# A change to a kernel

A Trainium2 kernel in raw Bass. Each change is traced through the code before it is run; then its result is given, and at the end why.

## The inputs

From the reference program:

~~~python
D_MODEL = 1024
BATCH = 1
SEQ = 512
DEPTH = 2
DEC_BATCH = 8
DEC_SEQ = 16
PAST_LEN = 1024
CHUNK = 64
N_HEADS = 16
HEAD_DIM = D_MODEL // N_HEADS
SB_BLOCK = 128
POOL_WINDOWS = (2, 4, 8, 16)
N_POOL_GROUPS = len(POOL_WINDOWS)
POOL_GROUP = D_MODEL // N_POOL_GROUPS
POOL_MAX = max(POOL_WINDOWS)
D_FF = ((8 * D_MODEL // 3 + 255) // 256) * 256
PLE_DIM = 256
N_POOL = (DEPTH + 1) // 2
N_SB = DEPTH // 2
ALPHA = (2.0 * DEPTH) ** 0.25
BETA = (8.0 * DEPTH) ** -0.25
LN_EPS = 1e-5
SB_SCALE = 1.0 / math.sqrt(HEAD_DIM)
kernel_name = "streaming_pool_stickbreak_hybrid"
_drawn_inputs = setup_inputs
def setup_inputs(seed: int = 0) -> dict:
    key = jax.random.key(seed)
    ks = jax.random.split(key, 20)
    nrm = jax.random.normal
    f32 = jnp.float32
    return {
        "x_prompt": nrm(ks[0], (BATCH, SEQ, D_MODEL), f32),
        "x_sample": nrm(ks[1], (DEC_BATCH, DEC_SEQ, D_MODEL), f32),
        "cache_k": nrm(ks[2], (N_SB, DEC_BATCH, PAST_LEN, N_HEADS, HEAD_DIM), f32),
        "cache_v": nrm(ks[3], (N_SB, DEC_BATCH, PAST_LEN, N_HEADS, HEAD_DIM), f32),
        "state_pool": nrm(ks[4], (N_POOL, DEC_BATCH, POOL_MAX - 1, D_MODEL), f32),
        "p_prompt": nrm(ks[5], (DEPTH, BATCH, SEQ, PLE_DIM), f32),
        "p_sample": nrm(ks[6], (DEPTH, DEC_BATCH, DEC_SEQ, PLE_DIM), f32),
        "ln_g": 1.0 + 0.02 * nrm(ks[7], (DEPTH, 4, D_MODEL), f32),
        "ln_b": 0.02 * nrm(ks[8], (DEPTH, 4, D_MODEL), f32),
        "ffn_w1": nrm(ks[9], (DEPTH, 2, D_MODEL, D_FF), f32) * D_MODEL ** -0.5,
        "ffn_w3": nrm(ks[10], (DEPTH, 2, D_MODEL, D_FF), f32) * D_MODEL ** -0.5,
        "ffn_w2": nrm(ks[11], (DEPTH, 2, D_FF, D_MODEL), f32) * (D_FF ** -0.5 * BETA),
        "pool_w": nrm(ks[12], (N_POOL, N_POOL_GROUPS, POOL_GROUP, POOL_GROUP), f32) * (POOL_GROUP ** -0.5 * BETA),
        "pool_scale": 1.0 + 0.02 * nrm(ks[13], (N_POOL, D_MODEL), f32),
        "sb_w_in": nrm(ks[14], (N_SB, D_MODEL, 3 * D_MODEL), f32) * D_MODEL ** -0.5,
        "sb_w_out": nrm(ks[15], (N_SB, D_MODEL, D_MODEL), f32) * (D_MODEL ** -0.5 * BETA),
        "ple_w_gate": nrm(ks[16], (DEPTH, D_MODEL, D_MODEL), f32) * D_MODEL ** -0.5,
        "ple_b_gate": 0.02 * nrm(ks[17], (DEPTH, D_MODEL), f32),
        "ple_w_proj": nrm(ks[18], (DEPTH, PLE_DIM, D_MODEL), f32) * (PLE_DIM ** -0.5 * BETA),
    }
def setup_inputs(seed=0):
    import zlib
    import numpy as np
    out = dict(_drawn_inputs(seed))
    spreads = {}
    factors = {'pool_scale': 23.673, 'ple_b_gate': 27.28}
    for name, (base, spread) in spreads.items():
        noise = np.random.default_rng([zlib.crc32(name.encode()), seed]).standard_normal(out[name].shape)
        drawn = base * np.exp(spread * noise) if base else spread * noise
        out[name] = __import__('jax').numpy.asarray(drawn.astype(out[name].dtype))
    for name, factor in factors.items():
        out[name] = (out[name] * factor).astype(out[name].dtype)
    return out
~~~

## The kernel

This version passes the check below. Parts that the changes do not touch are left out, as marked.

~~~python
from contextlib import ExitStack
import concourse.bass as bass
from concourse import mybir
P = 128
D_MODEL = 1024
SEQ = 512
DEPTH = 2
DEC_BATCH = 8
DEC_SEQ = 16
PAST = 1024
HEADS = 16
HEAD_DIM = D_MODEL // HEADS
# ... lines 13 to 121 left out
    for st, before in zip(stages, [None] + stages[:-1]):
        st.part0, st.y0, st.gate0, st.norm0, st.free0, st.u0 = part, y, gate, norm, free, units
        st.prev = before
# ... lines 125 to 127 left out
        st.piece0 = piece
# ... lines 129 to 132 left out
        if st.kind in ("down", "out", "embed"):
# ... lines 134 to 151 left out
def streaming_trunk(nc, x_prompt, x_sample, cache_k, cache_v, state_pool, p_prompt, p_sample, ln_g, ln_b, ffn_w1,
# ... lines 153 to 163 left out
    with ExitStack() as ctx:
# ... lines 165 to 170 left out
        ident = sb("ident", [P, P])
# ... lines 172 to 183 left out
        at = {k: ctx.enter_context(nc.sbuf_tensor("region_" + k, [P, n // 4], F32)) for k, n in sizes.items()}
        used = dict.fromkeys(sizes, 0)
        def place(where, name, shape, dt=F32, start=None):
# ... lines 187 to 192 left out
            base = nc.lookup_mls(at[where].name).memorylocations[0].addr
            return nc.alloc_sbuf_tensor_at(name, shape, dt, offset=base + start)
# ... lines 195 to 239 left out
        const_step = sem("const_step")
        const_r = sem("const_r")
# ... lines 242 to 312 left out
        for st in stages:
# ... lines 314 to 377 left out
        for st in stages:
# ... lines 379 to 424 left out
        def attend(pe, split_of, feature_major, out_early):
# ... lines 426 to 439 left out
            def keys_to_tokens(i, key):
# ... lines 441 to 443 left out
                for t in range(PROMPT_TILES) if key[0] == "kt4" else (PROMPT_TILES,):
                    ins = pe.transpose(ps[:, bank, (t % 4) * P:(t % 4 + 1) * P], k_t[i % 2][:, t * P:(t + 1) * P], ident[:])
                ins.then_inc(aux_full, 1)
            def cached_keys(i, key):
# ... lines 448 to 451 left out
                for kb in range(SB):
                    ins = pe.transpose(ps[:, bank, kb * P:(kb + 1) * P], k_raw[:, sample % 2, j, kb, :], ident[:])
# ... lines 454 to 462 left out
            def transpose_past(i, key):
                pe.wait_ge(past_saved, i + 1)
                bank = event_bank((i, key))
                for g in range(2):
                    ins = pe.transpose(ps[:, bank, g * P:(1 + g) * P], o_past[:, g, :], ident[:])
# ... lines 468 to 500 left out
            def suffix(i, u):
# ... lines 502 to 515 left out
                else:
                    su = UNITS[u][1]
                    pe.wait_ge(w_rows_done, 4 * i + su + 1)
                    for kb in range(SB):
                        ins = pe.transpose(z[:, kb * P:(kb + 1) * P], relu_s[:, su % 2, kb * P:(kb + 1) * P], ident[:])
# ... lines 521 to 686 left out
            for t in range(PROMPT_TILES):
                sp.wait_ge(x_norm, last.norm0 + t + 1)
                sp.dma_start(y_prompt[0, t * P:(t + 1) * P, :], x[:, t, :]).then_inc(y_stored, 16)
            ys = y_sample.rearrange("b s d -> (b s) d")
            for dh in range(2):
                sp.wait_ge(last_half, dh + 1)
                half = slice(dh * DH, (dh + 1) * DH)
                sp.dma_start(ys[:, half], x[:, PROMPT_TILES, half]).then_inc(y_stored, 16)
            sp.wait_ge(y_stored, 16 * (TILES + 1))
        @block.gpsimd
        def _(pool):
            step = [0]
            def link(ins):
                step[0] += 1
                ins.then_inc(const_step, 1)
                pool.wait_ge(const_step, step[0])
            def load_gb(st):
                for dst, src in zip(gains(st), (ln_g, ln_b)):
                    row = src[st.layer, st.ln:st.ln + 1, :]
                    pool.dma_start(dst[:, :], row.broadcast_to([P, D_MODEL])).then_inc(rows_loaded(st)[0], 16)
            def load_p(layer):
                pool.dma_start(p_tok[:, 0:PROMPT_TILES, :],
                               p_prompt[layer, 0].rearrange("(t p) d -> p t d", p=P)).then_inc(p_loaded, 16)
                pool.dma_start(p_tok[:, PROMPT_TILES, :],
                               p_sample[layer].rearrange("b s d -> (b s) d")).then_inc(p_loaded, 16)
            def build_bands():
                nw = len(WINDOWS)
                steps = [0]
                def link(ins):
                    steps[0] += 1
                    ins.then_inc(band_step, 1)
                    pool.wait_ge(band_step, steps[0])
                def keep(view, base, pattern, slope):
                    return pool.affine_select(out=view, in_=view, compare_op=ALU.is_ge, fill=0.0, base=base,
                                              pattern=pattern, channel_multiplier=slope)
                for k, w in enumerate(WINDOWS):
                    pool.memset(band[:, k], 1.0 / w)
                    pool.memset(band_prev[:, k], 1.0 / w)
                    ins = pool.memset(band_state[:, k], 1.0 / w)
                link(ins)
                for t in range(PREV):
                    k = next(k for k, w in enumerate(WINDOWS) if w > t + 1)
                    ins = pool.memset(band[:, k:, 0, t:t + 1], 1.0 / (t + 1))
                link(ins)
                for k, w in enumerate(WINDOWS):
                    keep(band[:, k], 0, [[0, 3], [1, P]], -1)
                    keep(band_prev[:, k], w - 1 - P, [[-1, PREV + 1]], 1)
                    ins = keep(band_state[:, k], w - 1 - PREV, [[-PREV, DEC_BATCH], [-1, DEC_SEQ]], 1)
                link(ins)
                for k, w in enumerate(WINDOWS):
                    keep(band[:, k], w - 1, [[0, 3], [-1, P]], 1)
                    ins = keep(band_state[:, k], PREV - 1, [[PREV, DEC_BATCH], [0, DEC_SEQ]], -1)
                link(ins)
                for k in range(nw):
                    ins = keep(band[:, k, 2], 0, [[-DEC_SEQ, DEC_BATCH], [0, DEC_SEQ]], 1)
                link(ins)
                for k in range(nw):
                    for kind in range(3):
# ... lines 745 to 758 stand in the diff
                                    pattern=[[0, 3], [1, P]], channel_multiplier=-1))
            own = mask_f[:, 0, :].rearrange("p (b s) -> p b s", s=DEC_SEQ)
            link(pool.affine_select(out=own, in_=own, compare_op=ALU.is_ge, fill=MASKED, base=0,
                                    pattern=[[-DEC_SEQ, DEC_BATCH], [0, DEC_SEQ]], channel_multiplier=1))
            build_bands()
            pool.wait_ge(w_hi_done, 4)
            load_gb(norms[0])
            for st in stages:
                if st.kind == "pool":
                    pool.wait_ge(acc_full, st.y0)
                    pool.dma_start(state_t[:, :], state_pool[0].rearrange("b r d -> (b r) d")).then_inc(state_loaded, 16)
                    load_gb(st)
                    window = st.prev
                    pool.wait_ge(x_norm, window.norm0 + PROMPT_TILES)
                    pool.dma_start(new_pool_prompt[0, 0], x[P - PREV:P, PROMPT_TILES - 1, :]).then_inc(rows_stored, 16)
                    pool.wait_ge(x_norm, window.norm0 + TILES)
                    for n in range(DEC_BATCH):
                        lo = (n + 1) * DEC_SEQ - PREV
                        pool.dma_start(new_pool_sample[0, n], x[lo:lo + PREV, PROMPT_TILES, :]).then_inc(pool_stored, 16)
                    load_gb(norms[2])
                    pool.wait_ge(piece_full, window.piece_at(TILES - 1))
                    load_p(0)
                if st.kind == "embed":
                    pool.wait_ge(acc_full, st.y0)
                    pool.dma_start(gate_bias[:, :], ple_b_gate[st.layer:st.layer + 1, :].broadcast_to([P, D_MODEL])
                                   ).then_inc(bias_loaded, 16)
                    pool.wait_ge(x_norm, st.norm0)
                    load_gb(st)
                    if st.layer == 0:
                        pool.wait_ge(x_norm, st.norm0 + TILES)
                        load_gb(norms[4])
                if st.kind == "v":
                    pool.wait_ge(acc_full, st.y0)
                    pool.memset(q_blk0[:], 0.0).then_inc(q_blk_zero, 1)
                    pool.memset(q_blk1[:], 0.0).then_inc(q_blk_zero, 1)
                    for n in range(2 * TILES):
                        dh, t = divmod(n, TILES)
                        dst = v_out[:, t, dh * DH:(dh + 1) * DH] if t < PROMPT_TILES else vs_out[:, dh * DH:(dh + 1) * DH]
                        pool.wait_ge(v_done, n + 1)
                        pool.dma_start(dst.rearrange("p (c f) -> p c f", f=P), v_tok[:, 4 * dh:4 * dh + 4, t, :]
                                       ).then_inc(v_stored, 16)
                if st.kind == "attention":
                    def split_o(c):
                        if c == 0:
                            pe_past = event_at[PAIRS - 1, ("kB",)][0] + 1
                            pool.wait_ge(aux_full, pe_past)
                        pool.wait_ge(ot_dve, c + 1)
                        pool.wait_ge(*evacuated((c, ("past",))))
                        o = o_t[:, c].rearrange("p t n -> p (t n)")
                        pool.tensor_copy(xt_hi[:, c, :], o).then_inc(o_hi_done, 1)
                        pool.wait_ge(o_hi_done, c + 1)
                        pool.tensor_tensor(xt_lo[:, c, :], o, xt_hi[:, c, :].bitcast(F32),
                                           ALU.subtract).then_inc(o_lo_done, 1)
                    for i in range(PAIRS):
                        pool.wait_ge(*evacuated((i, ("kt4",))))
                        pool.wait_ge(*evacuated((i, ("kt1",))))
                        col = slice(i * P, (i + 1) * P)
                        pool.dma_start(k_out[:, :, col], k_tok[:, :, :]).then_inc(k_stored, 16)
# ... lines 817 to 842 left out
        def _(se):
            done = [0]
            def cvt_to(limit):
                while done[0] < min(limit, n_units):
                    u = done[0]
                    if u in pool_units:
                        se.wait_ge(w_scaled, pool_units.index(u) + 1)
                    else:
                        se.wait_ge(w_loaded[raw_slot(u)], load_count[u])
                    if slot_before[u] is not None:
                        se.wait_ge(*freed[slot_before[u]])
                    elif u == first_out + QK_SLOTS:
                        se.wait_ge(z_full, NU * PAIRS)
                    elif u == first_out + QK_SLOTS + 1:
                        se.wait_ge(s_full, NU * PAIRS - 2)
                    elif u >= first_out:
                        se.wait_ge(pv_done, NU * PAIRS)
                        se.wait_ge(k_stored, 32 * PAIRS)
                    se.activation(ring[:, slot_of(u), 0, 0:cols_in(u)], raw[:, raw_slot(u), 0:cols_in(u)],
                                  ACT.Copy).then_inc(w_hi_done, 1)
                    done[0] += 1
            def before_attention(st, limit):
                cvt_to(min(limit, first_qk) if st.u0 < v_stage.u0 and limit > first_qk else limit)
# ... lines 866 to 868 left out
            def hi(st, t):
                if st.then == "none":
                    return
                k = st.piece_at(t)
                bank = piece_bank(k)
                se.wait_ge(piece_full, k)
                se.activation(xt_hi[:, :, t * P:(t + 1) * P],
                              ps[:, bank:bank + 2, :].rearrange("p b (c t) -> p (b c) t", t=P), ACT.Copy).then_inc(piece_hi, 1)
# ... lines 877 to 902 left out
            def attend_act():
# ... lines 904 to 943 left out
                for name in OF_NEXT[0:4]:
                    evacuate_event((0, (name,)))
                    if name == "qB":
                        cvt_to(first_qk + QK_SLOTS + 1)
                turned(0, 0, 0)
                evacuate_event((0, ("kt4",)))
                for i in range(PAIRS):
# ... lines 951 to 963 left out
                    if follows:
                        cvt_to(first_qk + 2 * i + 4)
                    softplus_hi(i, 1)
                    if last:
                        cvt_to(first_out + 2)
                    if follows:
                        evacuate_event((i + 1, ("qA",)))
                    if i:
                        weights(g - 1)
                    exp_ln(g + 2)
                    turned(i, 1, 0)
                    weights(g)
                    exp_ln(g + 3)
                    turned(i, 1, 1)
                    weights(g + 1)
                    if i:
                        save_samples(i - 1)
                    sample_rows(i, 2)
                    exp_ln(g + 4)
                    softplus_hi(i, 3)
                    if follows:
                        evacuate_event((i + 1, ("qB",)))
                    softplus_hi(i, 4)
                    weights(g + 2)
                    weights(g + 3)
                    exp_ln(g + 5)
                    turned(i, 2, 0)
                    sample_rows(i, 5)
                    turned(i, 2, 1)
                    exp_ln(g + 6)
                    weights(g + 4)
                    exp_ln(g + 7)
                    softplus_hi(i, 6)
                    if follows:
                        cvt_to(first_qk + 2 * i + 5)
                    softplus_hi(i, 7)
                    if follows:
                        evacuate_event((i + 1, ("kA",)))
                    weights(g + 5)
                    turned(i, 3, 0)
                    exp_ln(g + 8)
                    weights(g + 6)
                    if follows:
                        evacuate_event((i + 1, ("kB",)))
                    turned(i, 3, 1)
                    sample_rows(i, 8)
                    weights(g + 7)
                    if follows:
                        turned(i + 1, 0, 0)
                    exp_ln(g + 9)
                    if last:
                        cvt_to(first_out + 3)
                    if follows:
                        evacuate_event((i + 1, ("kt4",)))
                weights(NU * PAIRS - 2)
                cvt_to(first_out + 4)
                save_prompt(PAIRS - 1)
                sample_rows(PAIRS - 1, 9)
                weights(NU * PAIRS - 1)
                save_samples(PAIRS - 1)
                split_o(PAIRS - 1)
# ... lines 1025 to 1032 stand in the diff
                        se.preload_act_table(ACT.Silu)
                    last_of = {}
                    for n, (p, i) in enumerate(st.order(), st.part0 + 1):
                        se.wait_ge(gate_full, n)
                        if p in last_of:
                            se.wait_ge(h_lo_done, last_of[p])
                        last_of[p] = n
                        se.activation(act[:, PART[p]], ps[:, 2 * ((n - 1) % 2), 0:PART[p].stop - PART[p].start],
                                      ACT.Silu).then_inc(act_done, 1)
                        first = st.head and n == st.part0 + 1
                        if first:
                            hi(prev, 3)
                        se.wait_ge(prod_done, n)
                        se.activation(h_hi[:, i, PART[p]], act[:, PART[p]], ACT.Copy).then_inc(h_hi_done, 1)
                        if first:
                            hi(prev, 4)
                            before_attention(st, st.u0 + 5)
                        if st.head and n == st.part0 + 2:
                            before_attention(st, st.u0 + RING)
                        if p == 1:
                            before_attention(st, st.u0 + 2 * i + 2 + RING)
                if st.kind in ("down", "out"):
                    m = st.per_dh
                    if st.kind == "out":
                        cvt_to(st.u0 + RING)
                    before_attention(st, st.u0 + m + RING)
                    if st.ln is None:
                        before_attention(st, st.u0 + 2 * m + RING)
                        continue
                    deviation(st, 0)
                    deviation(st, 1)
                    hi(st, 0)
                    deviation(st, 2)
                    hi(st, 1)
                    deviation(st, 3)
                    before_attention(st, st.u0 + m + RING + 2)
                    hi(st, 2)
                    before_attention(st, st.u0 + m + RING + 3)
                    deviation(st, 4)
                if st.kind == "embed":
                    def sigmoid(n):
                        se.wait_ge(e_bias, st.gate0 + n + 1)
                        se.activation(e_act[:, n % 2, :], e_act[:, n % 2, :], ACT.Sigmoid).then_inc(e_sig, 1)
                    se.preload_act_table(ACT.Sigmoid)
                    sigmoid(0)
                    hi(prev, 3)
                    sigmoid(1)
                    hi(prev, 4)
                    cvt_to(st.u0 + st.per_dh)
                    for c in range(PLE // P):
                        p_hi_of(st, c)
                    cvt_to(st.u0 + RING)
                    for n in range(2, TILES):
                        if n == 4:
                            cvt_to(st.u0 + RING + 2)
                        sigmoid(n)
                    cvt_to(st.u0 + st.per_dh + RING)
                    sigmoid(TILES)
                    for t in range(TILES):
                        if t == 3:
                            hi(st, t - 1)
                        deviation(st, t)
                        if t in (1, 2):
                            hi(st, t - 1)
                        if t < TILES - 1:
                            sigmoid(TILES + t + 1)
                        if t == 3:
                            cvt_to(st.u0 + st.per_dh + RING + 1)
                    cvt_to(st.u0 + st.per_dh + RING + 4)
                if st.kind == "pool":
                    cvt_to(st.u0 + 2 + 4)
                    hi(prev, 3)
                    deviation(st, 0)
                    hi(prev, 4)
                    deviation(st, 1)
                    hi(st, 0)
                    deviation(st, 2)
                    hi(st, 1)
                    hi(st, 2)
                    deviation(st, 3)
                    deviation(st, 4)
                if st.kind == "v":
                    for n in range(2 * TILES):
# ... lines 1116 to 1121 left out
                        if n < 2:
                            hi(prev, 3 + n)
                        if n == 1:
                            cvt_to(st.u0 + RING)
                        if n == 3:
                            cvt_to(st.u0 + 8)
                        if n == 5:
                            cvt_to(first_qk + QK_SLOTS)
# ... lines 1130 to 1132 left out
        def _(ve):
            step = [0]
            def link(ins):
                step[0] += 1
                ins.then_inc(dve_step, 1)
                ve.wait_ge(dve_step, step[0])
            done = [0]
            def cvt_to(limit):
                while done[0] < min(limit, n_units):
                    u = done[0]
                    n = cols_in(u)
                    if u in pool_units:
                        ve.wait_ge(scale_loaded, 16)
                        ve.wait_ge(w_loaded[raw_slot(u)], load_count[u])
                        ve.tensor_tensor(raw[:, raw_slot(u), :], raw[:, raw_slot(u), :], scale_row,
                                         ALU.mult).then_inc(w_scaled, 1)
                    ve.wait_ge(w_hi_done, u + 1)
                    ve.tensor_tensor(ring[:, slot_of(u), 1, 0:n], raw[:, raw_slot(u), 0:n],
                                     ring[:, slot_of(u), 0, 0:n].bitcast(F32), ALU.subtract).then_inc(w_split, 1)
                    done[0] += 1
            def before_attention(st, limit):
                cvt_to(min(limit, first_qk) if st.u0 < v_stage.u0 and limit > first_qk else limit)
            def statistics(t, dh):
                return ve.bn_stats(stats[:, t, 6 * dh:6 * dh + 6], x[:, t, dh * DH:(dh + 1) * DH])
            def moments(t, last_stats):
                link(last_stats)
# ... lines 1159 to 1185 left out
            def rescale(st, t):
                ve.wait_ge(std_done, st.norm0 + t + 1)
                link(ve.reciprocal(rstd[:, t:t + 1], std[:, t:t + 1]))
# ... lines 1189 to 1191 left out
            def rescale_last(st, t):
                ve.wait_ge(std_done, st.norm0 + t + 1)
                link(ve.reciprocal(rstd[:, t:t + 1], std[:, t:t + 1]))
# ... lines 1195 to 1245 left out
            def attend_dve():
# ... lines 1247 to 1289 left out
                    ve.tensor_tensor(xt_lo[:, c, :], o_t[:, c].rearrange("p t n -> p (t n)"), xt_hi[:, c, :].bitcast(F32),
                                     ALU.subtract).then_inc(last_lo_done, 1)
                def turned(i, su, half):
                    evacuate_event((i, ("kT", su, 2 * half + 1)))
                sample_queries(0)
                cvt_to(first_qk + QK_SLOTS + 1)
                turned(0, 0, 0)
                evacuate_event((0, ("kt1",)))
                for i in range(PAIRS):
                    g = NU * i
                    follows = i + 1 < PAIRS
                    last = not follows
                    neg_abs(g)
                    neg_abs(g + 1)
                    turned(i, 0, 1)
                    softplus(i, 0)
                    softplus(i, 1)
                    if follows:
                        cvt_to(first_qk + 2 * i + 4)
                    neg_abs(g + 2)
                    turned(i, 1, 0)
                    evacuate_event((i, ("tot",)))
                    neg_abs(g + 3)
                    sample_sums(i, 2)
                    if last:
                        cvt_to(first_out + 2)
                    neg_abs(g + 4)
                    turned(i, 1, 1)
                    softplus(i, 3)
                    softplus(i, 4)
                    if i:
                        evacuate_event((i - 1, ("past",)))
                    neg_abs(g + 5)
                    turned(i, 2, 0)
                    sample_sums(i, 5)
                    if follows:
                        sample_queries(i + 1)
                    neg_abs(g + 6)
                    neg_abs(g + 7)
                    turned(i, 2, 1)
                    softplus(i, 6)
                    softplus(i, 7)
                    if follows:
                        cvt_to(first_qk + 2 * i + 5)
                    neg_abs(g + 8)
                    turned(i, 3, 0)
                    if last:
                        turned(i, 3, 1)
                    sample_sums(i, 8)
                    if follows:
                        turned(i, 3, 1)
                    neg_abs(g + 9)
                    if follows:
                        turned(i + 1, 0, 0)
                    sample_sums(i, 9)
                    if follows:
                        evacuate_event((i + 1, ("kt1",)))
                    if last:
                        cvt_to(first_out + 3)
                cvt_to(first_out + 4)
                evacuate_event((PAIRS - 1, ("past",)))
                split_o(PAIRS - 1)
            ve.wait_ge(const_step, 5)
            ve.tensor_copy(ident_r[:], ident[:])
            ve.tensor_copy(neg_tri[:], tri_f[:])
            ve.tensor_copy(neg_ones[:], ones_f[:])
            ve.tensor_copy(mask_r[:], mask_f[:]).then_inc(const_r, 1)
            for st in stages:
                prev = st.prev
                if st.kind == "load":
                    for t in range(3):
                        low(st, t)
                    cvt_to(4)
                if st.kind == "gu":
                    if st.head:
                        low(prev, 3)
                    for n, (p, i) in enumerate(st.order(), st.part0 + 1):
                        ve.wait_ge(act_done, n)
                        ve.wait_ge(up_full, n)
                        ve.scalar_tensor_tensor(act[:, PART[p]], act[:, PART[p]], 0.5,
                                                ps[:, 2 * ((n - 1) % 2) + 1, 0:PART[p].stop - PART[p].start],
                                                ALU.mult, ALU.mult).then_inc(prod_done, 1)
                        if st.head and n == st.part0 + 1:
                            low(prev, 4)
                        ve.wait_ge(h_hi_done, n)
                        ve.tensor_tensor(h_lo[:, i, PART[p]], act[:, PART[p]], h_hi[:, i, PART[p]].bitcast(F32),
                                         ALU.subtract).then_inc(h_lo_done, 1)
                        if st.head and n == st.part0 + 1:
                            before_attention(st, st.u0 + 5)
                        if st.head and n == st.part0 + 2:
                            before_attention(st, st.u0 + RING)
                        if p == 1:
                            before_attention(st, st.u0 + 2 * i + 2 + RING)
                if st.kind in ("down", "out"):
                    m = st.per_dh
                    if st.kind == "out":
                        cvt_to(st.u0 + RING)
                    for n in range(4):
                        evacuate(st, n)
                    before_attention(st, st.u0 + m - 1 + RING)
                    evacuate(st, 4)
                    before_attention(st, st.u0 + m + RING)
                    if st.ln is None:
                        for n in range(5, 9):
                            evacuate(st, n)
                        before_attention(st, st.u0 + m + 3 + RING)
                        evacuate(st, 9)
                        before_attention(st, st.u0 + 2 * m + RING)
                        continue
                    for t in range(TILES):
                        evacuate(st, TILES + t)
                        normalise(st, t)
                        if t == 3:
                            before_attention(st, st.u0 + m + RING + (1 if st.kind == "out" else 2))
                        if 1 <= t <= 3:
                            low(st, t - 1)
                        if t == 3:
                            before_attention(st, st.u0 + m + RING + 3)
                if st.kind == "embed":
                    def add_bias(n):
                        dh = n // TILES
                        if n == 0:
                            ve.wait_ge(bias_loaded, 16 * (st.layer + 1))
                        ve.wait_ge(eg_full, st.gate0 + n + 1)
# ... lines 1414 to 1419 left out
                    cvt_to(st.u0 + st.per_dh)
# ... lines 1421 to 1426 left out
                    cvt_to(st.u0 + RING)
                    for n in range(TILES):
                        if n == 4:
                            cvt_to(st.u0 + RING + 2)
# ... lines 1431 to 1433 left out
                    cvt_to(st.u0 + st.per_dh + RING)
                    add_bias(TILES)
                    for t in range(TILES):
# ... lines 1437 to 1443 left out
                        if t == 3:
# ... lines 1445 to 1447 left out
                            cvt_to(st.u0 + st.per_dh + RING + 1)
                    normalise(st, TILES - 1)
                    cvt_to(st.u0 + st.per_dh + RING + 4)
                if st.kind == "pool":
# ... lines 1452 to 1467 left out
                    cvt_to(st.u0 + 2 + 4)
# ... lines 1469 to 1488 left out
                if st.kind == "v":
                    low(prev, 3)
                    low(prev, 4)
                    cvt_to(first_qk + QK_SLOTS)
# ... lines 1493 to 1495 left out
        def _(pe):
# ... lines 1497 to 1505 left out
                        ins = mm(ps[:, bank, 0:n], ring[:, slot_of(u), hl, c * P:(c + 1) * P], xx[:, c, cols],
                                 c == 0 and hl == 0 and xx is xt_hi, c == DC - 1 and hl == 1)
                return ins
            def feature_major_head(st, u, bank):
                cols = PART[0]
                n = cols.stop - cols.start
                for part, (hl, xx) in enumerate(((0, xt_hi), (0, xt_lo), (1, xt_hi))):
                    if part == 0:
                        pe.wait_ge(piece_hi, st.prev.piece_at(2))
                        pe.wait_ge(w_hi_done, u + 1)
                    if part == 1:
                        pe.wait_ge(piece_lo, st.prev.piece_at(2))
                    if part == 2:
                        split_of(u)
                    for c in range(DC):
                        ins = mm(ps[:, bank, 0:n], ring[:, slot_of(u), hl, c * P:(c + 1) * P], xx[:, c, cols],
                                 c == 0 and part == 0, c == DC - 1 and part == 2)
                return ins
            def token_major(bank, x_hi, x_lo, c, t, u, at, first, last):
                cols = slice(t * P, (t + 1) * P)
                for hl, xx in ((0, x_hi), (0, x_lo), (1, x_hi)):
                    ins = mm(ps[:, bank, :], xx[:, c, cols], ring[:, slot_of(u), hl, at:at + DH],
                             first and hl == 0 and xx is x_hi, last and hl == 1)
                return ins
            def out_early(n):
                pe.wait_ge(wt_done, NU * PAIRS - 3 + n)
                for c in range(DC - 1):
                    pe.wait_ge(o_lo_done, c + 1)
                    if c % 2 == 0:
                        split_of(out_stage.u0 + c // 2)
                    token_major(n % 4, xt_hi, xt_lo, c, n, out_stage.u0 + c // 2, (c % 2) * DH, c == 0, False)
            def piece_banks(k):
                if k > 3:
                    pe.wait_ge(piece_lo, k - 2)
                return piece_bank(k)
            def turn(st, t):
                if st.then == "none":
                    return
                if st.kind == "load":
                    pe.wait_ge(x_loaded[t], 16)
                else:
                    pe.wait_ge(x_norm, st.norm0 + t + 1)
                k = st.piece_at(t)
                bank = piece_banks(k)
                if st.then == "window" and t == 0:
                    pe.wait_ge(band_step, 6)
                if st.then == "window" and t == PROMPT_TILES:
                    pe.wait_ge(state_loaded, 16)
                for c in range(DC):
                    out = ps[:, bank + c // 4, (c % 4) * P:(c % 4 + 1) * P]
                    chunk = slice(c * P, (c + 1) * P)
                    if st.then == "split":
                        ins = pe.transpose(out, x[:, t, chunk], ident[:])
                        continue
                    window = c * len(WINDOWS) // DC
                    kind = 2 if t == PROMPT_TILES else min(t, 1)
                    ins = mm(out, x[:, t, chunk], band[:, window, kind, :], c % 4 == 0, True)
                    if kind == 2:
                        ins = mm(out, state_t[:, chunk], band_state[0:DEC_BATCH * PREV, window, :], False, True)
# ... lines 1565 to 1572 stand in the diff
                    for t in range(3):
                        turn(st, t)
                if st.kind == "gu":
                    y_end = st.y0
                    for n, (p, i) in enumerate(st.order(), st.part0 + 1):
                        bank = 2 * ((n - 1) % 2)
                        u = st.u0 + 2 * i
                        place_in_stage = n - st.part0
                        if st.head and p == 1 and i == 0:
                            pe.wait_ge(piece_lo, prev.piece_at(4))
                        if p == 0 and not (st.head and place_in_stage == 1):
                            split_of(u)
                        if place_in_stage > 2:
                            pe.wait_ge(act_done, n - 2)
                        elif y_end:
                            pe.wait_ge(x_upd, y_end - (1 if place_in_stage == 1 else 0))
                        if st.head and place_in_stage == 1:
                            feature_major_head(st, u, bank).then_inc(gate_full, 1)
                            turn(prev, 3)
                        else:
                            feature_major(u, p, bank).then_inc(gate_full, 1)
                        if p == 0:
                            split_of(u + 1)
                        if place_in_stage > 2:
                            pe.wait_ge(prod_done, n - 2)
                        elif y_end:
                            pe.wait_ge(x_upd, y_end - (1 if place_in_stage == 1 and prev.kind in ("pool", "embed") else 0))
                        feature_major(u + 1, p, bank + 1).then_inc(up_full, 1)
                        if st.head and place_in_stage == 1:
                            turn(prev, 4)
                if st.kind in ("down", "out"):
                    k_chunks, x_hi, x_lo = (FH, h_hi, h_lo) if st.kind == "down" else (DC, xt_hi, xt_lo)
                    counted = {"down": 5, "out": 3}[st.kind]
                    for n in range(2 * TILES):
                        dh, t = divmod(n, TILES)
                        if st.kind == "out" and n < 4:
                            if n == 0:
                                pe.wait_ge(last_lo_done, 1)
                                split_of(st.u0 + 3)
                            token_major(n % 4, x_hi, x_lo, DC - 1, t, st.u0 + 3, DH, False, True
                                        ).then_inc(acc_full, 1)
                            continue
                        if n >= 4:
                            pe.wait_ge(x_upd, st.y0 + n - 3)
                        elif st.kind == "down":
                            if n % 2 == 0:
                                pe.wait_ge(act_done, st.part0 - 1 + n // 2)
                            else:
                                pe.wait_ge(prod_done, st.part0 - 1 + n // 2)
                        for c in range(k_chunks):
                            u = st.u0 + dh * st.per_dh + c // 2
                            if st.kind == "down" and n == 0 and c == 0:
                                pe.wait_ge(h_lo_done, prev.part_at(0, FH - 2))
                            if st.kind == "down" and n == 0 and c == FH - 1:
                                pe.wait_ge(h_lo_done, prev.part_at(0, FH - 1))
                            if st.kind == "down" and n == 3 and c == 0:
                                pe.wait_ge(h_lo_done, st.part0)
                            if t == 0 and c % 2 == 0:
                                split_of(u)
# ... lines 1632 to 1637 left out
                if st.kind == "embed":
# ... lines 1639 to 1669 left out
                    def turn_inputs(c):
# ... lines 1671 to 1674 left out
                        for t in range(TILES):
                            ins = pe.transpose(ps[:, bank + t // 4, (t % 4) * P:(t % 4 + 1) * P],
                                               p_tok[:, t, c * P:(c + 1) * P], ident[:])
                        ins.then_inc(piece_full, 1)
                    gate(0)
                    turn(prev, 3)
                    gate(1)
                    turn(prev, 4)
                    turn_inputs(0)
                    gate(2)
                    turn_inputs(1)
                    gate(3)
                    for n in range(4):
                        projection(n)
                    for n in range(4, 2 * TILES):
                        gate(n)
                        projection(n)
                if st.kind == "pool":
                    def mix(t):
                        bank = 2 - 2 * (t % 2)
                        pe.wait_ge(piece_lo, prev.piece_at(t))
                        pe.wait_ge(x_upd, st.y0 + (-2, 0, 1, 2, 3)[t])
                        if t == 0:
                            split_of(st.u0)
                            split_of(st.u0 + 1)
                        width = D_MODEL // len(WINDOWS)
                        for g in range(len(WINDOWS)):
                            out = ps[:, bank + g // 2, (g % 2) * width:(g % 2 + 1) * width]
                            for c in range(2):
                                for hl, xx in ((0, xt_hi), (0, xt_lo), (1, xt_hi)):
                                    ins = mm(out, xx[:, 2 * g + c, t * P:(t + 1) * P],
                                             ring[:, slot_of(st.u0 + c), hl, g * width:(g + 1) * width],
                                             g % 2 == 0 and c == 0 and hl == 0 and xx is xt_hi, c == 1 and hl == 1)
                        ins.then_inc(acc_full, 1)
                    mix(0)
                    turn(prev, 3)
                    mix(1)
                    turn(prev, 4)
                    mix(2)
                    mix(3)
                    turn(st, 0)
                    mix(4)
                    turn(st, 1)
                    turn(st, 2)
                if st.kind == "v":
                    for n in range(2 * TILES):
                        dh, t = divmod(n, TILES)
                        if n >= 4:
                            pe.wait_ge(v_done, n - 3)
                        elif n < 2:
                            pe.wait_ge(x_upd, st.y0 - 1 + n)
                        if dh == 0:
                            pe.wait_ge(piece_lo, prev.piece_at(t))
                        for c in range(DC):
                            u = st.u0 + dh * st.per_dh + c // 2
                            if t == 0 and c % 2 == 0:
                                split_of(u)
                            ins = token_major(n % 4, xt_hi, xt_lo, c, t, u, (c % 2) * DH, c == 0, c == DC - 1)
                            if t == TILES - 1 and c % 2 == 1 and c // 2 < 3:
                                ins.then_inc(w_free, 1)
                        ins.then_inc(v_full, 1)
# ... lines 1736 to 1741 stand in the diff
_OUTS = [(1, SEQ, D_MODEL), (DEC_BATCH, DEC_SEQ, D_MODEL), (1, 1, SEQ, HEADS, HEAD_DIM), (1, 1, SEQ, HEADS, HEAD_DIM),
         (1, DEC_BATCH, DEC_SEQ, HEADS, HEAD_DIM), (1, DEC_BATCH, DEC_SEQ, HEADS, HEAD_DIM), (1, 1, PREV, D_MODEL),
         (1, DEC_BATCH, PREV, D_MODEL)]
def kernel(**inputs):
    import numpy as _np
    import concourse.bacc as _bacc
    from concourse import mybir as _mybir
    from concourse.bass_utils import run_bass_kernel_spmd as _run
    nc = _bacc.Bacc("TRN2", target_bir_lowering=False, num_devices=1)
    arrays, args = {}, []
    for name in _INS:
        a = _np.ascontiguousarray(inputs[name])
        arrays[f"in_{name}_dram"] = a
        args.append(nc.dram_tensor(f"in_{name}_dram", a.shape, _mybir.dt.from_np(a.dtype), kind="ExternalInput").ap())
    for n, shape in enumerate(_OUTS):
        args.append(nc.dram_tensor(f"out_{n}_dram", shape, _mybir.dt.float32, kind="ExternalOutput").ap())
    streaming_trunk(nc, *args)
    r = _run(nc, [arrays], core_ids=[0])
    return tuple(r.results[0][f"out_{n}_dram"] for n in range(len(_OUTS)))
~~~

## The check

Each version is built for the chip and then run in the instruction-level simulator with its race detector on. The run must end, and the outputs must be finite and agree with the reference within bounds. A version can fail by a data race, a semaphore race, a deadlock, NaN or inf, wrong values, a read of memory that it has not written, or a refusal by the build. The simulator fills memory that was never written with NaN and refuses most reads of bytes that still belong to an earlier tile. The race detector takes semaphore waits and drains, with what follows from them, as order. Queue order serves between TensorE's matmuls and transposes, except in the row-tile case below; on another engine it does not order a compute instruction's write after an earlier compute instruction's read, whatever the distance. It also counts as data races, when nothing orders them, two engines on one PSUM bank and 32-partition quadrant, reads included; two matmuls from different row tiles of one tiling mode into one bank and quadrant; and two Pool instructions in which different Q7 cores both read or both write the same 16 partitions, the cores being counted from each operand's start partition. A wait on an engine's compute instruction covers its earlier compute instructions. Most reads of SBUF or PSUM bytes last written under another tensor's name are refused, padding included.

## Change 1, to the kernel above

~~~diff
--- before.py
+++ after.py
@@ -745,14 +745,14 @@
                         ins = pool.tensor_tensor(band[:, k, kind], band[:, k, kind], ident[:], ALU.subtract)
                 link(ins)
             norms = [st for st in stages if st.ln is not None]
-            pool.memset(ident[:], 0.0)
+            link(pool.memset(ident[:], 0.0))
+            link(pool.affine_select(out=ident[:], in_=ident[:], compare_op=ALU.not_equal, fill=1.0, base=0,
+                                    pattern=[[-1, P]], channel_multiplier=1))
             pool.memset(tri_f[:], -1.0)
             pool.memset(ones_f[:], -1.0)
             pool.memset(eps[:], EPS)
             pool.memset(one[:], 1.0)
             link(pool.memset(mask_f[:], 0.0))
-            link(pool.affine_select(out=ident[:], in_=ident[:], compare_op=ALU.not_equal, fill=1.0, base=0,
-                                    pattern=[[-1, P]], channel_multiplier=1))
             link(pool.affine_select(out=tri_f[:], in_=tri_f[:], compare_op=ALU.is_ge, fill=0.0, base=0,
                                     pattern=[[-1, P]], channel_multiplier=1))
             link(pool.affine_select(out=mask_f[:], in_=mask_f[:], compare_op=ALU.is_gt, fill=MASKED, base=0,
@@ -1025,8 +1025,10 @@
             for st in stages:
                 prev = st.prev
                 if st.kind == "load":
-                    for t in range(3):
-                        hi(st, t)
+                    hi(st, 0)
+                    hi(st, 1)
+                    cvt_to(1)
+                    hi(st, 2)
                     cvt_to(4)
                 if st.kind == "gu":
                     if st.head:
@@ -1565,8 +1567,7 @@
                     elif t:
                         ins = mm(out[:, 0:PREV], x[96:P, t - 1, chunk], band_prev[96:P, window, 0:PREV], False, True)
                 ins.then_inc(piece_full, 1)
-            pe.wait_ge(const_step, 5)
-            pe.wait_ge(const_r, 1)
+            pe.wait_ge(const_step, 2)
             for st in stages:
                 prev = st.prev
                 if st.kind == "load":
@@ -1736,6 +1737,8 @@
                         if n < 2:
                             turn(prev, 3 + n)
                 if st.kind == "attention":
+                    pe.wait_ge(const_step, 5)
+                    pe.wait_ge(const_r, 1)
                     attend(pe, split_of, feature_major, out_early)
 _INS = ["x_prompt", "x_sample", "cache_k", "cache_v", "state_pool", "p_prompt", "p_sample", "ln_g", "ln_b", "ffn_w1",
         "ffn_w3", "ffn_w2", "pool_w", "pool_scale", "sb_w_in", "sb_w_out", "ple_w_gate", "ple_b_gate", "ple_w_proj"]
~~~

### Trace

1. The hunks in diff order.
 - Pool constants: `link(pool.memset(ident[:], 0.0))` is now linked, and the `ident` select moves directly behind it. This touches `ident` and the count of `const_step`. The selects on `tri_f` and `mask_f` keep their mutual order.
 - ScalarE, stage "load": `cvt_to(1)` goes between `hi(st, 1)` and `hi(st, 2)`. This touches `ring`, `raw`, `w_hi_done` and `piece_hi`.
 - TensorE start: `const_step` >= 5 and `const_r` >= 1 become `const_step` >= 2.
 - TensorE, stage "attention": the two old waits, 5 and 1, now stand before `attend(...)`.

2. Count `const_step` before the change. `link` does `step[0] += 1`, `ins.then_inc(const_step, 1)`, then a wait for that value. The linked instructions were:
 - memset of `mask_f`: 1
 - `ident` select: 2
 - `tri_f` select: 3
 - `mask_f` is_gt select: 4
 - `own` select (`mask_f[:, 0, :]`): 5

 The total was 5, so a wait for 5 meant that all constants were complete. `build_bands` defines its own `link` on `band_step` and adds nothing here.

3. Count after the change:
 - memset of `ident`: 1
 - `ident` select: 2
 - memset of `mask_f`: 3
 - `tri_f` select: 4
 - `mask_f` is_gt select: 5
 - `own` select: 6

 The total is 6. Any consumer that still waits for 5 is released after the is_gt select and before the `own` select has finished. The printed consumers are therefore checked one by one.

4. TensorE at its start: `pe.wait_ge(const_step, 2)`. Is `ident` complete at 2? Its memset is 1 and its select is 2, and Pool waits for 1 before issuing the select. The first `turn` for the "load" stage does `pe.transpose(out, x[:, t, chunk], ident[:])` and needs only `ident` and `x_loaded[t]`. This closes. The later Pool reader of `ident` in `build_bands` only reads, and its engine waited for 2.

5. TensorE between its start and attention: does anything need `const_r` earlier? The printed stages use `ident`, `band` (behind `band_step` 6), `state_t` (behind `state_loaded`), `ring`, `xt_hi`, `xt_lo` and `h_hi`/`h_lo`. The converted constants `ident_r`, `neg_tri`, `neg_ones` and `mask_r` do not appear in those printed lines. Lines 1639 to 1669 of "embed" are left out, so they are not judged. In attention `pe.wait_ge(const_r, 1)` precedes `attend`, which covers VectorE's four copies.

6. VectorE at its start, unchanged:
 `ve.wait_ge(const_step, 5)`
 `ve.tensor_copy(ident_r[:], ident[:])`
 `ve.tensor_copy(neg_tri[:], tri_f[:])`
 `ve.tensor_copy(neg_ones[:], ones_f[:])`
 `ve.tensor_copy(mask_r[:], mask_f[:]).then_inc(const_r, 1)`
 The first three sources are ready at 5: `ident` at 2, `tri_f` at 4, and `ones_f` is covered by the mask memset at 3, which follows it on Pool. The fourth source is the question: is all of `mask_f` final at 5?

7. The `own` view is `mask_f[:, 0, :].rearrange("p (b s) -> p b s", s=DEC_SEQ)`, 8 x 16 = 128 columns of plane 0. The select reads and writes it in place (`out=own, in_=own`) and increments `const_step` to 6. Pool issues it as soon as its own wait for 5 is met, which is the same value that releases VectorE. The copy to `mask_r` reads every plane of `mask_f`, plane 0 included.

8. Is there another edge between those two? On Pool's side, `own` waits only for `const_step` 5, so it does not wait for VectorE. On VectorE's side, no wait stands between the wait for 5 and the mask copy; the three copies in front take time but are not synchronisation. The Trainium skill's architecture page states that the engines run in parallel and synchronize only through semaphores, and that unsynced access to the same memory is a hazard. Pool's write of plane 0 and VectorE's read of plane 0 are thus unordered on every schedule. This is a data race in SBUF.

9. Does the later TensorE wait repair it? `const_step` 5 and `const_r` 1 in attention order TensorE after the copy, not the copy after `own`. Neither adds an edge between Pool and VectorE. The finding stands. If the copy reads early, `mask_r` plane 0 would lack the own-sample bound, a value error, but the unordered access is met long before attention.

10. ScalarE's `cvt_to(1)`: can it stall? With `done[0]` = 0 it handles unit 0. It waits for `w_loaded[raw_slot(0)]` or, for a pool unit, `w_scaled`; then it writes the ring and raises `w_hi_done` to 1. In the printed trunk the first consumer stage follows "load". If unit 0 is not a pool unit, the wait is on a DMA only. The SP issue lines and the unit list are left out, so the load's own gating cannot be read.

11. VectorE beside it: `low` for t = 0..2, then `cvt_to(4)`, which waits `w_hi_done` >= 1 to 4. ScalarE still produces units 0 to 3 in order, and `cvt_to(4)` continues from `done[0]` = 1. Pool's `pool.wait_ge(w_hi_done, 4)` still sees 4. TensorE's `turn(st, 2)` has k = 3 if the pieces start at 1, so `piece_banks` adds no wait on `piece_lo`; no cycle shows.

12. Pool's same-engine order: `tri_f`, `ones_f`, `eps` and `one` are set before the linked mask memset, and Pool waits for 3 before the `tri_f` select. The moved `ident` pair is linked on both steps. Nothing is lost there. ScalarE's first use of `eps` has its waits in omitted lines, so it is not judged.

13. Weighing: the new TensorE wait and the ScalarE insertion hold on the printed lines. The added `link` shifts the final select from 5 to 6 while `ve.wait_ge(const_step, 5)` stays, so VectorE's read of `mask_f[:, 0, :]` has no order against Pool's in-place select. That is certain on every schedule and occurs in the preamble, before any wrong value could reach an output. The forecast is a data race.

Verdict before the run: it fails with a data race (chance of passing: 3 in 100).

### Result

The version failed with a data race.

~~~text
RaceCondition: Single-core race (core 0)
WRITE(mask_f_61) without proper synchronization with prior op READ(mask_f_61) which is DVE instruction #4, but this WRITE is only synchronized with DVE instructions through #0.
Prior Instruction I-4554 : DVE TensorCopy out=[dt.float32r@mask_r_set:[[384, 128], [1, 384]]] in=[dt.float32@mask_f_61_set:[[384, 128], [1, 384]]]  update:S[const_r]++1
Current Instruction I-1189 :  PL TensorScalarAffineSelect out=[dt.float32@mask_f_61_set:[[384, 128], [1, 128]]] in=[R[Pool_val_-251658240_1190], dt.float32@mask_f_61_set:[[384, 128], [1, 128]]] base=0 pattern=[[-16, 8], [0, 16]] channel_multiplier=1 compare_op=AluOpType.is_ge fill_value=nan  update:S[const_step]++1
~~~

## Trying a fix

Step 8 found this fault: DVE instruction I-4554 reads `mask_f_61`, Pool's `own` select I-1189 writes it, and `const_step` 5 no longer covers that select. Unlinking the `tri_f` select, which no Pool step needs awaited, makes `own` number 5 again and mends both waits for 5.

~~~diff
--- before.py
+++ after.py
@@ -754,6 +754,6 @@
             pool.memset(one[:], 1.0)
             link(pool.memset(mask_f[:], 0.0))
-            link(pool.affine_select(out=tri_f[:], in_=tri_f[:], compare_op=ALU.is_ge, fill=0.0, base=0,
-                                    pattern=[[-1, P]], channel_multiplier=1))
+            pool.affine_select(out=tri_f[:], in_=tri_f[:], compare_op=ALU.is_ge, fill=0.0, base=0,
+                               pattern=[[-1, P]], channel_multiplier=1)
             link(pool.affine_select(out=mask_f[:], in_=mask_f[:], compare_op=ALU.is_gt, fill=MASKED, base=0,
                                     pattern=[[0, 3], [1, P]], channel_multiplier=-1))
~~~

The counts become `ident` 1 and 2, mask memset 3, is_gt select 4, `own` 5. A wait for 4 or more also covers the earlier `tri_f` select, whose memset lies behind 3, so VectorE reads finished constants. The remaining risk is a left-out ScalarE wait for 1 or 2 that once covered `eps` and `one`, since those memsets now need 3. A wait for the old total stays sound, so a pass is likely. Chance of passing: 88 in 100.

The patched version passed the check.

The run confirms that `own` as the fifth increment orders the mask copy behind it; the patched version was not run on a chip. The patch cures the fault and keeps every part of the change. It gives up only Pool's stop after the `tri_f` select, which no printed Pool line relies on. VectorE's wait could be raised to match the sixth increment instead. The forecast's ScalarE wait is a guess at left-out lines; the check found no fault there.

## Why change 1 failed

A wait covers the compute instructions whose increments bring the counter to its value, and the compute instructions that the same engine issued before them; a later instruction of the chain is not covered. The rule comes from the code's count, the check's description and the Trainium skill's architecture page. Before the change the `own` select was the fifth increment, so VectorE's wait for 5 covered it. A chip is exposed too: the copy may take plane 0 before the `is_ge` bound is applied, giving wrong mask values (not run).

The trace in hindsight. The forecast was right, and by the real cause. Steps 3, 7 and 8 decided it, and they hold when recounted. Steps 5, 10 and 12 left points open on left-out lines: the "embed" reads, the SP loads and ScalarE's use of `eps`. The patched version keeps the early TensorE start and `cvt_to(1)` and changes only the link of the `tri_f` select, so those places pass the check; that settles nothing about the chip. No second fault was named.

To carry over. When a change adds, removes or moves a linked instruction in a chain that counts one semaphore, recount the chain and compare every fixed wait value on the other engines with the new number of the last instruction that the code behind the wait depends on.
